# A change to a kernel

A Trainium2 kernel in raw Bass. Each change is traced through the code before it is run; then its result is given, and at the end why.

## The inputs

From the reference program:

~~~python
D_MODEL = 1024
BATCH = 1
SEQ = 512
DEPTH = 1
DEC_BATCH = 8
DEC_SEQ = 4
PAST_LEN = 2048
PAGE_SIZE = 128
N_META = 16
MLA_HEADS = 8
QK_NOPE = 64
QK_ROPE = 32
V_DIM = 64
Q_RANK = 256
KV_RANK = 128
ROPE_THETA = 10000.0
Q_BLOCK = 128
SM_SCALE = (QK_NOPE + QK_ROPE) ** -0.5
ML_HEADS = 4
ML_DH = 128
ML_W = ML_HEADS * ML_DH
CHUNK = 64
MLA_W = MLA_HEADS * V_DIM
MIX_W = MLA_W + ML_W
O_CQ = 0
O_CKV = O_CQ + Q_RANK
O_KR = O_CKV + KV_RANK
O_MQ = O_KR + QK_ROPE
O_MK = O_MQ + ML_W
O_MV = O_MK + ML_W
O_MO = O_MV + ML_W
O_G = O_MO + ML_W
IN_W = O_G + 2 * ML_HEADS
PEER_HEADS = 8
N_KEYS = 128
N_EXPERTS = N_KEYS * N_KEYS
PEER_DQ = 256
PEER_TOPK = 16
PEER_BLOCK = 256
DN_ALPHA = (2.0 * DEPTH) ** 0.25
DN_BETA = (8.0 * DEPTH) ** -0.25
EPS = 1e-5
kernel_name = "hymba_mla_mlstm_peer_step"
~~~

The reference program's inputs, by name, type and shape:

~~~text
x_prompt: float32 [1, 512, 1024]
x_sample: float32 [8, 4, 1024]
cache_ckv: float32 [1, 160, 128, 128]
cache_kpe: float32 [1, 160, 128, 32]
page_table: int32 [8, 16]
state_C: float32 [1, 8, 4, 128, 128]
state_n: float32 [1, 8, 4, 128]
state_m: float32 [1, 8, 4]
meta_tokens: float32 [16, 1024]
ln_in_g: float32 [1024]
ln_in_b: float32 [1024]
w_in: float32 [1, 1024, 2472]
b_gates: float32 [1, 8]
q_norm_g: float32 [1, 256]
w_qb: float32 [1, 256, 768]
kv_norm_g: float32 [1, 128]
w_kvb: float32 [1, 128, 1024]
mh_norm_g: float32 [1, 512]
w_o: float32 [1, 1024, 1024]
ln1_g: float32 [1, 1024]
ln1_b: float32 [1, 1024]
w_pq: float32 [1, 1024, 2048]
sub_keys: float32 [1, 8, 2, 128, 128]
expert_u: float32 [1, 16384, 1024]
expert_v: float32 [1, 16384, 1024]
ln2_g: float32 [1, 1024]
ln2_b: float32 [1, 1024]
~~~

## The kernel

This version passes the check below. Parts that the changes do not touch are left out, as marked.

~~~python
from contextlib import ExitStack
import concourse.bass as bass
from concourse import mybir
ALU = mybir.AluOpType
ACT = mybir.ActivationFunctionType
F32 = mybir.dt.float32
F32R = mybir.dt.float32r
I32 = mybir.dt.int32
U32 = mybir.dt.uint32
AX = mybir.AxisListType.X
D = 1024
KD = D // 128
NS = 32
SB, SS = 8, 4
# ... lines 15 to 17 left out
R = (80, 128, 96, 128, 128)
T = (0, 80, 208, 304, 432)
TI = len(R)
ST = 2
# ... lines 22 to 24 left out
GW = (208, 352)
# ... lines 26 to 28 left out
MH, DH = 4, 128
# ... lines 30 to 32 left out
PH, NK, TOPK = 8, 128, 16
ALPHA = float(2.0 ** 0.25)
BIG = 1e30
SLOTS = PH * TOPK
# ... lines 37 to 39 left out
CH = 32
NCH = GW[1] // CH
FSETS = (NF, SLOTS)
RING = 6
# ... lines 44 to 55 stand in the diff
              smask=SB * NS, lsel=NS, selb=SB, lastb=SB, pmask=1, part=1, part32=1, cos=TI * 16, sin=TI * 16)
VECS = dict(qg=QR, kvg=KVR, mhg=MH * DH, bg=2 * MH, m0=MH)
def offsets(table, at=0):
# ... lines 59 to 65 left out
HID = 5864
LNV = HID + TI * D
FB = LNV + 2 * D
HTA = FB + 7168
HTB = HTA + KD * GW[0]
TT0 = HTB + KD * GW[1]
# ... lines 72 to 78 left out
XB = ZK0 + 3 * 3 * 512
PQ0 = XB + 2 * KD * 512
# ... lines 81 to 85 left out
def build(nc, x, consts, vecs, lnin, ln1, ln2, wts, w_qb, w_uk, w_uv, sub_keys,
          eu, ev, ur, vr, cache, kpet, pages, ct0, nt0,
          o_y, o_ckv, o_kpe, o_c, o_n, o_m, o_cs, o_ns):
    with ExitStack() as ctx:
        lo = ctx.enter_context(nc.sbuf_tensor("lo", [128, BODY], F32))
# ... lines 91 to 96 stand in the diff
        hi = whole.enter_context(nc.sbuf_tensor("hi", [128, TOP - BODY], F32))
        whole.close()
        def view(off, *dims, rows=128, r0=0):
            n = 1
            for d in dims:
                n *= d
            assert off + n <= BODY or off >= BODY, (off, n)
            a = lo[r0:r0 + rows, off:off + n] if off < BODY else hi[r0:r0 + rows, off - BODY:off - BODY + n]
            if len(dims) == 1:
                return a
            if len(dims) == 2:
                return a.rearrange("p (a b) -> p a b", a=dims[0])
            if len(dims) == 3:
                return a.rearrange("p (a b c) -> p a b c", a=dims[0], b=dims[1])
            return a.rearrange("p (a b c d) -> p a b c d", a=dims[0], b=dims[1], c=dims[2])
        def const(name, *dims, rows=128):
            off, n = (CO | VO)[name]
            return view(off, *(dims or (n,)), rows=rows)
# ... lines 115 to 134 left out
        lf, cum, cs = small(TI, MH), small(TI, MH), small(TI, MH)
        mmab = small(TI, 2, MH)
# ... lines 137 to 139 left out
        emm, am, nm = small(TI, MH), small(TI, MH), small(TI, MH)
# ... lines 141 to 144 left out
        cst = small(MH * DH + MH)
        nq, nqs = small(MH, SB, rows=NS), small(MH, rows=NS)
        wss, mlast, mrow = small(MH, rows=NS), small(MH, rows=NS), small(1, rows=NS)
        sR, wsb, aLb = small(MH, SB, rows=NS), small(MH, SB, rows=NS), small(MH * SB)
        nst, numT = small(MH, SB), small(MH, NS)
# ... lines 150 to 153 left out
        hid = view(HID, TI, D)
        lnv = view(LNV, 2, D)
        hT = [view(HTA, KD, GW[0]), view(HTB, KD, GW[1])]
# ... lines 157 to 202 left out
        ct = view(att[1].ct, MH * SB, DH)
# ... lines 204 to 232 left out
        ring = [view(FB + n * D, D) for n in range(RING)]
        FT = FB + RING * D
        idxs = view(FT, 2, SLOTS).bitcast(U32)
        gval, adot, hk = (view(FT + n * 2 * SLOTS, 2, SLOTS) for n in (1, 2, 3))
# ... lines 237 to 242 left out
        stage = [view(XB + n * NK * CH, NK, CH) for n in range(2)]
# ... lines 244 to 250 stand in the diff
        def rounded(name, at, *dims):
# ... lines 252 to 259 left out
        xh = rounded("xh", TT0, KD, GW[1])[:, :, :]
        xl = rounded("xl", TT0 + KD * GW[1], KD, GW[1])[:, :, :]
# ... lines 262 to 272 left out
        def as32(ap):
            return ap.bitcast(F32)
        s = {n: sem(n) for n in (
            "zeroed x0_in x1_in x_in ident_in consts_in ln_in ln1_in ln2_in w_in0 w_in1 uk_in qb_in ct_in sk_in "
            "dve_step act_step var_ready std_ready ln_done ht_ps ht_done z_ps z_done ssq_ready rms_std tok_done tt_ps tt_done "
# ... lines 278 to 296 stand in the diff
        def grp(i):
            return int(i >= ST)
# ... lines 299 to 313 left out
        def bc(ap, axis, n):
            return ap.unsqueeze(axis).broadcast_to(list(ap.shape[:axis]) + [n] + list(ap.shape[axis:]))
        block = ctx.enter_context(nc.Block())
        @block.sync
        def _(sp):
# ... lines 319 to 336 left out
                    sp.dma_start(o_ckv[tile(i), :], z0[0:R[i], i, QR:QR + KVR]).then_inc(s["out_tok"], 16)
                    sp.dma_start(o_kpe[tile(i), :], z0[0:R[i], i, QR + KVR:QR + KVR + ROPE]).then_inc(s["out_tok"], 16)
# ... lines 339 to 356 left out
            sp.wait_ge(s["ln_done"], TI)
# ... lines 358 to 364 stand in the diff
                chunk(n)
                if n == 7:
                    sp.wait_ge(s["ht_ps"], TI + 1)
                    sp.dma_start(hid[NF:128, 0, :], hid[0:NF, 0, :]).then_inc(s["dup_in"], 16)
            for n in range(13, 16):
                chunk(n)
            sp.wait_ge(s["tk_pick"], 2)
            sp.dma_start(wqb, w_qb).then_inc(s["qb_in"], 16)
            sp.dma_start(nst, nt0).then_inc(s["ct_in"], 16)
            def load_pages(b):
                with sp.Fori(0, PAGES // 8) as kq:
                    for r in range(4):
                        row = sp.value_load(pfirst[0:1, bass.ds(kq * 4 + (b * PAGES + r), 1)], min_val=0,
                                            max_val=cache.shape[0] - PAGE)
                        sp.dma_start(cach[b % 2][:, bass.ds(kq * 4 + r, 1), :].rearrange("p a c -> p (a c)"),
# ... lines 380 to 386 stand in the diff
            load_pages(1)
            for b in range(2, SB):
# ... lines 389 to 407 stand in the diff
            def load_u(pair, p):
                sp.dma_start(uraw[p].rearrange("p a d -> p (a d)"), eu[pair]).then_inc(u_in[p], 16)
            def load_v(pair, p):
                sp.dma_start(vraw[p].rearrange("p a d -> p (a d)"), ev[pair]).then_inc(v_in[p], 16)
# ... lines 412 to 447 stand in the diff
            sp.wait_ge(s["f_done"], 2 * sum(FSETS))
            sp.wait_ge(s["y_ps"], NK)
            sp.dma_start(ring[0][0:NF, :], hid[NF:128, 0, :]).then_inc(s["acc_in"], 16)
            for n, i in enumerate((1, 2, 3, 4)):
                sp.wait_ge(s["ln_done"], 2 * TI + n + 1)
                sp.dma_start(o_y[tile(i), :], hid[0:R[i], i, :]).then_inc(s["out_y"], 16)
# ... lines 454 to 457 left out
        def _(pe):
# ... lines 459 to 619 left out
                                 start=False, stop=True, tile_position=(0, 0)).then_inc(s["sm_s"], 1)
            def sm_turn(b):
                pe.wait_ge(s["sm_max"], b + 1)
                nc.tensor.transpose(ps[0:NS, 5, 128:256], smx, ident).then_inc(s["sm_mt"], 1)
            def sm_spread(b):
                pe.wait_ge(s["sm_dg"], b + 1)
                nc.tensor.matmul(ps[:, 5, 256:256 + NS], ones[0:NS, :], smd, start=True, stop=True).then_inc(s["sm_mb"], 1)
# ... lines 627 to 642 left out
                nc.tensor.transpose(ps[:, 7, 0:NS], smo, ident[0:NS, 0:NS]).then_inc(s["sm_t"], 1)
# ... lines 644 to 678 left out
            def old_states():
                pe.wait_ge(s["ct_in"], 32)
                for h in range(MH):
                    for b in range(SB):
                        nc.tensor.matmul(ps[:, 1, h * NS + 4 * b:h * NS + 4 * b + 4], ct[:, h * SB + b, :],
                                         mqT[1][:, h, 4 * b:4 * b + 4], start=True, stop=True)
                for h in range(MH):
# ... lines 686 to 705 stand in the diff
                last.then_inc(s["sst_ps"], 1)
                for b in range(SB):
                    pe.wait_ge(s["vwb_ready"], b + 1)
                    if b >= 2:
                        pe.wait_ge(s["sst_done"], b)
# ... lines 711 to 763 left out
            def expert_queries(g):
                pe.wait_ge(s["sk_in"], 16)
                for hp in range(2 * PH):
# ... lines 767 to 770 left out
                    if hp >= 4:
                        pe.wait_ge(s["pq_done"], b - 3)
                    for k in range(KD):
                        last = nc.tensor.matmul(ps[:, b % 4, 0:GW[g]], wring[:, n % 2, k, (hp % 4) * 128:(hp % 4 + 1) * 128],
                                                hT[g][:, k, :], start=(k == 0), stop=(k == KD - 1))
                    last.then_inc(s["pq_ps"], 1)
                    if hp >= 1:
# ... lines 778 to 784 stand in the diff
                    if i > ST:
                        pe.wait_ge(s["tr_done"], i - ST)
# ... lines 787 to 792 stand in the diff
                        if q >= 4:
                            pe.wait_ge(s["ev_done"], q - 3)
                        for u in range(4):
# ... lines 796 to 801 stand in the diff
                    pe.wait_ge(s["a_done"], n_free)
                for k in range(KD):
                    for a, b in ((uh, xh), (uh, xl), (ul, xh)):
                        last = nc.tensor.matmul(ps[:, 6 + p, 0:GW[1]], a[p][:, k * 128:(k + 1) * 128], b[:, k, :],
                                                start=(k == 0 and b is xh and a is uh), stop=(k == KD - 1 and a is ul))
                last.then_inc(s["s_ps"], 1)
            def down(p, n_h, first, final):
                pe.wait_ge(s["hl_done"], n_h)
                pe.wait_ge(s["vl_done"], n_h)
                for i in GROUPS[1]:
                    for a, b in ((hh, vh), (hh, vl), (hl, vh)):
                        for half in range(2):
                            last = nc.tensor.matmul(ps[0:R[i], 2 * slot(i) + half, :], a[p][:, local(i)],
                                                    b[p][:, half * 512:(half + 1) * 512],
# ... lines 816 to 826 stand in the diff
                if m + 1 < TI:
                    hidden_transposes(m + 1)
                projection(0, *(divmod(m, 2) if m < 8 else (4, m - 8)))
# ... lines 830 to 858 left out
            pe.wait_ge(s["sm_done"], SB)
# ... lines 860 to 863 left out
            mixed(1)
# ... lines 865 to 878 stand in the diff
            def step(ins):
# ... lines 880 to 882 left out
            def copy(out, in_):
                return nc.scalar.activation(out, in_, ACT.Copy)
# ... lines 885 to 1032 left out
            def softmax_exp(i, nh):
                act.wait_ge(s["tk_lin"], i + 1)
                nc.scalar.activation(ex[:, i % 2, 0:nh], cv2[i % 2][:, 0:nh], ACT.Exp).then_inc(s["tk_exp"], 1)
            def fetched_gelu(i):
                act.wait_ge(s["dots_done"], i + 1)
                n = FSETS[i]
                nc.scalar.activation(adot[:, i, 0:n], adot[:, i, 0:n], ACT.Gelu_apprx_tanh).then_inc(s["gg_done"], 1)
            def gates_copy(q):
                act.wait_ge(s["gm_ps"], q + 1)
                c, t = divmod(q, CH // 4)
                if t == 0 and c >= 2:
# ... lines 1044 to 1050 stand in the diff
                    if i > ST:
# ... lines 1052 to 1059 stand in the diff
                act.wait_ge(u_in[p[0]], n_in)
                if n_free is not None:
                    act.wait_ge(s["s_ps"], n_free)
                copy(uh[p[1]], uraw[p[0]][:, p[1], :]).then_inc(s["uh_done"], 1)
            def round_v(p, n_in, n_free):
                act.wait_ge(v_in[p[0]], n_in)
                if n_free is not None:
                    act.wait_ge(s["y_ps"], n_free)
                copy(vh[p[1]], vraw[p[0]][:, p[1], :]).then_inc(s["vh_done"], 1)
            def hidden_gelu(p, n_s, n_free):
                act.wait_ge(s["s_ps"], n_s)
                if n_free is not None:
                    act.wait_ge(s["hl_done"], n_free)
                nc.scalar.activation(ab[:, p, :], ps[:, 6 + p, 0:GW[1]], ACT.Gelu_apprx_tanh).then_inc(s["a_done"], 1)
            def round_hidden(p, n_hd, n_free):
                act.wait_ge(s["hd_done"], n_hd)
# ... lines 1076 to 1091 stand in the diff
                if i:
                    hidden_copies(i - 1)
# ... lines 1094 to 1119 left out
            forget_logs(1)
            attention(ST, TI - 1, samples=True)
# ... lines 1122 to 1150 stand in the diff
        def _(pool):
            nc.gpsimd.memset(view(V_END, HID - V_END), 0.0)
            nc.gpsimd.memset(view(Z0, TI * Z0W), 0.0).then_inc(s["zeroed"], 1)
            def fetch(n, table, i, k):
                if n >= RING:
                    pool.wait_ge(s["f_done"], n - RING + 1)
                nc.gpsimd.indirect_dma_start(ring[n % RING], None, table,
                                             bass.IndirectOffsetOnAxis(idxs[:, i, k:k + 1], 0)).then_inc(r_in[n % RING], 16)
# ... lines 1159 to 1165 left out
            def u_fetches(n0, n1):
                for n in range(n0, n1):
                    i = int(n >= NF)
                    if n in (0, NF):
                        pool.wait_ge(s["tk_pick"], i + 1)
                    fetch(n, ur, i, n - i * NF)
# ... lines 1172 to 1178 stand in the diff
            at = RING
            for b in range(SB):
                u_fetches(at, at + U_SAMPLE)
                at += U_SAMPLE
                if b + 2 < SB:
                    pool.wait_ge(s["sm_o"], b + 1)
# ... lines 1185 to 1205 stand in the diff
            steps = [0]
# ... lines 1207 to 1234 left out
                v.tensor_copy(pidx, pf).then_inc(s["idx_ready"], 1)
# ... lines 1236 to 1319 left out
            def fetched_gates(i):
                dve.wait_ge(s["gg_done"], i + 1)
                n = FSETS[i]
                v.tensor_tensor(hk[:, i, 0:n], adot[:, i, 0:n], gval[:, i, 0:n], ALU.mult)
# ... lines 1324 to 1372 left out
            def ml_tile(i):
# ... lines 1374 to 1439 left out
                v.tensor_scalar(rs4[0:r], mvh[0:r, :, 1], 1e-5, None, ALU.add).then_inc(s["hvar"], 1)
# ... lines 1441 to 1452 left out
                step(v.tensor_tensor(hf, hf, const("mhg", rows=r), ALU.mult))
# ... lines 1454 to 1475 stand in the diff
                step(v.tensor_tensor(nf, nf, aLb, ALU.mult))
                v.tensor_tensor(nf, nf, ps[:, 6, 0:32], ALU.add).then_inc(s["sst_done"], 1)
                def state_values(b):
                    if b >= 2:
                        dve.wait_ge(s["sst_ps"], b)
# ... lines 1481 to 1492 left out
            def sm_max(b):
# ... lines 1494 to 1499 left out
                v.tensor_tensor(smx[0:NS], smx[0:NS], own, ALU.max).then_inc(s["sm_max"], 1)
# ... lines 1501 to 1503 left out
                v.tensor_scalar(smd, ident[0:NS, 0:NS], mrow, None, ALU.mult).then_inc(s["sm_dg"], 1)
# ... lines 1505 to 1515 left out
                v.tensor_reduce(sme, pT[b % 2][:, 0:PAGES, :].rearrange("p g q -> p q g"), AX, ALU.add).then_inc(s["sm_sum"], 1)
# ... lines 1517 to 1519 left out
                v.tensor_scalar(smo, ps[0:NS, 6, 0:KVR], mrow, None, ALU.mult).then_inc(s["sm_div"], 1)
            def sm_out(b):
                dve.wait_ge(s["sm_t"], b + 1)
                v.tensor_copy(olT[1][:, :, 4 * b:4 * b + 4], ps[:, 7, 0:NS].rearrange("p (h t) -> p h t", h=NH)).then_inc(s["sm_done"], 1)
# ... lines 1524 to 1530 left out
                    v.scalar_tensor_tensor(seg, seg, ALPHA, ps[0:r, m % 4, :], ALU.mult, ALU.add).then_inc(s["res_done"], 1)
# ... lines 1532 to 1570 left out
                v.tensor_tensor(cv[:, 0:nh], cv[:, 0:nh], bc(tsum[:, 0:nh], 2, TOPK), ALU.subtract).then_inc(s["tk_lin"], 1)
# ... lines 1572 to 1617 left out
                    v.tensor_copy(idxs[:, i, 0:n], cf[:, 0:n]).then_inc(s["tk_pick"], 1)
# ... lines 1619 to 1642 left out
            def low_u(p, n):
                dve.wait_ge(s["uh_done"], n)
                v.tensor_tensor(ul[p[1]], uraw[p[0]][:, p[1], :], as32(uh[p[1]]), ALU.subtract).then_inc(s["ul_done"], 1)
            def low_v(p, n):
                dve.wait_ge(s["vh_done"], n)
                v.tensor_tensor(vl[p[1]], vraw[p[0]][:, p[1], :], as32(vh[p[1]]), ALU.subtract).then_inc(s["vl_done"], 1)
            def gated(a, n_g, n):
                dve.wait_ge(g_in[a // 4], n_g)
                dve.wait_ge(s["a_done"], n)
                h3 = ab[:, a % 2, :].rearrange("p (c t) -> p c t", c=NCH)
                v.tensor_tensor(h3, h3, gt[a // 4][:, :, a % 4, :], ALU.mult).then_inc(s["hd_done"], 1)
            def low_hidden(p, n):
# ... lines 1655 to 1679 stand in the diff
                    for k in range(LATE * q // 8, LATE * (q + 1) // 8):
# ... lines 1681 to 1688 stand in the diff
                for q in range(8):
                    block_step(j, q, final)
                    for u in range(2):
                        add_rows(j, n, 1, j * 16 + (2 * q + u - 16 * U_LOOP), None if first and n == 0 else done[1])
# ... lines 1693 to 1699 stand in the diff
            dve.wait_ge(s["x0_in"], 16)
# ... lines 1701 to 1736 left out
            for i in GROUPS[1]:
                ml_tile(i)
                dots(at, at + U_TILE)
                at += U_TILE
            new_states()
# ... lines 1742 to 1748 stand in the diff
                at += U_KEYS // 4
# ... lines 1750 to 1780 stand in the diff
            dve.wait_ge(s["y_ps"], NK)
# ... lines 1782 to 1791 left out
def shape_constants():
# ... lines 1793 to 1796 left out
    at = R[0]
    for i in range(1, TI):
        first = NS if i == ST else 0
# ... lines 1800 to 1817 left out
        for name, at in (("lt0", 0), ("ltc", 1), ("lt2", ST)):
# ... lines 1819 to 1872 left out
    eu = a["expert_u"][0].reshape(NK, NK // 2, 2, KD, 128).transpose(1, 4, 2, 3, 0).reshape(NK // 2, 128, 2 * D)
# ... lines 1874 to 1891 left out
        args.append(nc.dram_tensor(name, v.shape, mybir.dt.from_np(v.dtype), kind="ExternalInput").ap())
    for name, shape in outs.items():
        args.append(nc.dram_tensor(name, shape, F32, kind="ExternalOutput").ap())
# ... lines 1895 to 1905 left out
~~~

## The check

Each version is built for the chip and then run in the instruction-level simulator with its race detector on. The run must end, and the outputs must be finite and agree with the reference within bounds. A version can fail by a data race, a semaphore race, a deadlock, NaN or inf, wrong values, a read of memory that it has not written, or a refusal by the build. The simulator fills memory that was never written with NaN and refuses most reads of bytes that still belong to an earlier tile.

## Change 1, to the kernel above

~~~diff
--- before.py
+++ after.py
@@ -44,12 +44,16 @@
 CHUNKS = 11
 LATE = 12
 U_SAMPLE = 4
-U_LAST = 8
-U_TILE = 8
+U_LAST = 16
+U_TILE = 12
 U_STATES = 8
-U_KEYS = 24
+U_KEYS = 40
 U_PRE = SB * U_SAMPLE + PH * U_LAST // 8 + 3 * U_TILE + U_STATES + U_KEYS
-U_LOOP = 8
+U_LOOP = 5
+HS = 24
+HS_GAP = 8
+HS_TURN = 2
+V_EARLY = 6 * HS // 8
 MASKW = [T[i] + R[i] for i in range(TI)]
 MASKO = [sum(MASKW[:i]) for i in range(TI)]
 CONSTS = dict(ident=128, iota=128, ones=128, mask=sum(MASKW), lt0=R[0], ltc=128, lt2=R[ST], sl63=128, sl127=128, sl95=128,
@@ -91,6 +95,7 @@
         ps = ctx.enter_context(nc.psum_tensor("ps", [128, 8, 512], F32))
         def sem(name):
             return ctx.enter_context(nc.semaphore(name))
+        early = nc.dram_tensor("early", [HS // 2, 128, 2, GW[1]], F32, kind="Internal").ap()
         held = nc.dram_tensor("held", [TI - ST, 128, D], F32, kind="Internal").ap()
         gates = nc.dram_tensor("gates", [NCH * NK, NK * CH], F32, kind="Internal").ap()
         whole = ExitStack()
@@ -244,7 +249,10 @@
         SCE = ZONE + 6144
         uraw = [view(at, 2, D) for at in (HTB, ZONE)]
         vraw = [view(ZONE + at, 2, D) for at in (2048, 4096)]
-        ab = view(HTB + 2048, 2, GW[1])
+        ab = view(PQ0, 2, GW[1])
+        ue = [view(TT0 + n * 2 * D, 2, D) for n in range(2)]
+        ae = [view(TT0 + 4 * D + n * GW[1], GW[1]) for n in range(2)]
+        ea = [view(HTA + n * 2 * GW[1], 2, GW[1]) for n in range(2)]
         gt = [view(XB + 4096 + p * NCH * 4 * CH, NCH, 4, CH) for p in range(2)]
         assert SCE + D <= ZT
         placed = [BODY]
@@ -278,19 +286,21 @@
             "q_ps q_done rot_done qrt_ps qrt_done qrc_ready qrs_ps qs_ready ls_abs ls_log lf_ready cum_ps cs_ready "
             "mla_s mla_max mla_exp mla_p mla_tps mla_pt mla_o mla_done "
             "dg_ready dg_ps ml_m ml_w ml_qk ml_int ml_sel ws_lin ws_exp vw_ready cst_ps cst_done ml_p ml_tps ml_pt ml_num ml_h "
-            "hvar hstd ml_gated inter_ps numt_done numi_ps inter_done "
-            "mlast_ps sws_lin sws_exp sel_ready sel_ps wsb_done vwb_ready sst_ps sst_done "
-            "held_out held_in pb_in idx_ready c_in0 c_in1 d_in0 d_in1 sm_s sm_max sm_mt sm_dg sm_mb sm_sub sm_exp sm_sum sm_o sm_div sm_t sm_done "
-            "xm_ps xm_done wo_ps res_done pq_ps pq_done sc_ps sc_done tk_lists tk_lin tk_exp tk_pick dup_in "
+            "hvar hstd ml_gated inter_ps inter_done "
+            "nst_ps sst_lin sws_exp vwb_ready sst_ps sst_done "
+            "held_io pb_in idx_ready c_in0 c_in1 d_in0 d_in1 sm_s sm_max sm_mt sm_dg sm_mb sm_sub sm_exp sm_sum sm_o sm_div sm_t sm_done "
+            "xm_ps xm_done wo_ps res_done pq_ps pq_done sc_ps sc_done tk_lin tk_exp tk_pick dup_in "
             "r_in0 r_in1 r_in2 r_in3 r_in4 r_in5 f_done dots_done gg_done "
             "tr_ps tr_done oh1_done oh2_done gm_ps ev_done gs_in0 gs_in1 "
-            "u_in0 u_in1 v_in0 v_in1 g_in0 g_in1 xh_done xl_done uh_done ul_done vh_done vl_done s_ps a_done hd_done hh_done hl_done "
-            "y_ps acc_in out_tok out_c out_cs out_y").split()}
+            "early_in0 early_in1 es_ps ea_done eo_out0 eo_out1 u_in0 u_in1 v_in0 v_in1 g_in0 g_in1 xh_done xl_done uh_done ul_done vh_done vl_done s_ps a_done hd_done hh_done hl_done "
+            "y_ps acc_in out_tok out_state out_y").split()}
         w_in = [s["w_in0"], s["w_in1"]]
         c_in, d_in = [s[f"c_in{n}"] for n in range(2)], [s[f"d_in{n}"] for n in range(2)]
         r_in = [s[f"r_in{n}"] for n in range(RING)]
         u_in, v_in, g_in = ([s[f"{k}_in0"], s[f"{k}_in1"]] for k in "uvg")
         gs_in = [s["gs_in0"], s["gs_in1"]]
+        early_in = [s["early_in0"], s["early_in1"]]
+        eo_out = [s[f"eo_out{n}"] for n in range(2)]
         ZB, QB, MB, WB, PB = (0, 12), (0, 14), (0, 6), (0, 4), (0, 16)
         NZ, NQ, NX, NW = (12, 16), (14, 15), (6, 7), (4, 6)
         NJ = TI * NH
@@ -358,7 +368,7 @@
             sp.dma_start(lnv, ln1).then_inc(s["ln1_in"], 16)
             chunk(5)
             sp.wait_ge(s["ht_ps"], TI)
-            sp.dma_start(held.rearrange("i p d -> p i d"), hid[:, ST:TI, :]).then_inc(s["held_out"], 16)
+            sp.dma_start(held.rearrange("i p d -> p i d"), hid[:, ST:TI, :]).then_inc(s["held_io"], 16)
             chunk(6)
             tokens_out(0)
             for n in range(7, 13):
@@ -380,7 +390,7 @@
                                      cache[bass.ds(row, PAGE), :])\
                             .then_inc(c_in[b % 2], 16)
             sp.wait_ge(s["idx_ready"], 1)
-            sp.wait_ge(s["held_out"], 16)
+            sp.wait_ge(s["held_io"], 16)
             load_pages(0)
             tokens_out(1)
             sp.wait_ge(s["qs_ready"], 1)
@@ -389,19 +399,18 @@
                 sp.wait_ge(s["sm_o"], b - 1)
                 load_pages(b)
             sp.wait_ge(s["sm_done"], SB)
-            sp.dma_start(hid[:, ST:TI, :], held.rearrange("i p d -> p i d")).then_inc(s["held_in"], 16)
+            sp.dma_start(hid[:, ST:TI, :], held.rearrange("i p d -> p i d")).then_inc(s["held_io"], 16)
             sp.dma_start(lnv, ln1).then_inc(s["ln1_in"], 16)
             sp.wait_ge(s["mla_o"], NJ)
             sp.dma_start(ct, ct0).then_inc(s["ct_in"], 16)
             sp.wait_ge(s["cst_done"], TI)
-            sp.dma_start(o_c, cst[:, 0:512]).then_inc(s["out_c"], 16)
-            sp.dma_start(o_n, cst[:, 512:516]).then_inc(s["out_c"], 16)
-            sp.dma_start(o_m.rearrange("(i p) h -> p i h", p=128), mmab[:, :, 1, :]).then_inc(s["out_c"], 16)
+            sp.dma_start(o_c, cst[:, 0:512]).then_inc(s["out_state"], 16)
+            sp.dma_start(o_n, cst[:, 512:516]).then_inc(s["out_state"], 16)
+            sp.dma_start(o_m.rearrange("(i p) h -> p i h", p=128), mmab[:, :, 1, :]).then_inc(s["out_state"], 16)
             sp.wait_ge(s["sst_done"], SB + 1)
-            sp.dma_start(o_cs, ct).then_inc(s["out_cs"], 16)
-            sp.dma_start(o_ns, nst).then_inc(s["out_cs"], 16)
-            sp.wait_ge(s["out_c"], 48)
-            sp.wait_ge(s["out_cs"], 32)
+            sp.dma_start(o_cs, ct).then_inc(s["out_state"], 16)
+            sp.dma_start(o_ns, nst).then_inc(s["out_state"], 16)
+            sp.wait_ge(s["out_state"], 80)
             for n in range(16, 22):
                 chunk(n)
             table = gates.rearrange("(c e) (b t) -> e c b t", c=NCH, t=CH)
@@ -412,36 +421,68 @@
             def load_gates(quad, p):
                 sp.dma_start(gt[p].rearrange("p c b t -> p c (b t)"),
                              table[:, :, bass.ds(quad * 4, 4), :].rearrange("e c b t -> e c (b t)")).then_inc(g_in[p], 16)
-            sp.wait_ge(s["xl_done"], 1)
+            def load_early_u(pair):
+                sp.dma_start(ue[pair % 2].rearrange("p a d -> p (a d)"), eu[pair]).then_inc(early_in[pair % 2], 16)
+            def store_early(b):
+                sp.wait_ge(s["ea_done"], b + 1)
+                sp.dma_start(early[b // 2, :, b % 2, :], ae[b % 2]).then_inc(eo_out[b % 2], 16)
+                if b % 2 and b // 2 + 2 < HS // 2:
+                    load_early_u(b // 2 + 2)
+            def load_early_a(pair):
+                sp.dma_start(ea[pair % 2], early[pair]).then_inc(early_in[pair % 2], 16)
             sp.wait_ge(s["out_tok"], 32 * TI)
-            load_u(0, 0)
+            sp.wait_ge(s["xm_done"], MB[1] + NX[1])
+            load_early_u(0)
+            load_early_u(1)
+            for b in range(HS_GAP + HS_TURN):
+                store_early(b)
             for c in range(NCH):
+                if c < (HS - HS_GAP - HS_TURN) // 2:
+                    store_early(HS_GAP + HS_TURN + 2 * c)
+                    store_early(HS_GAP + HS_TURN + 2 * c + 1)
                 if c == (T[TI - 1] - S0) // CH + 1:
                     sp.wait_ge(s["oh2_done"], (T[TI - 1] - S0) // 4 + 1)
                     load_v(0, 0)
-                    load_u(1, 1)
+                    load_u(HS // 2 + 1, 1)
                     sp.dma_start(lnv, ln2).then_inc(s["ln2_in"], 16)
+                    for n in range(2):
+                        sp.wait_ge(eo_out[n], 8 * HS)
+                    load_early_a(0)
+                    load_early_a(1)
                 sp.wait_ge(s["ev_done"], CH // 4 * (c + 1))
                 sp.dma_start(gates[c * NK:(c + 1) * NK, :], stage[c % 2].rearrange("p e t -> p (e t)")).then_inc(gs_in[c % 2], 16)
             load_v(1, 1)
             sp.wait_ge(gs_in[0], 16 * ((NCH + 1) // 2))
             sp.wait_ge(gs_in[1], 16 * (NCH // 2))
-            for p in range(2):
-                load_gates(p, p)
+            for q in range(2):
+                load_gates(q, q)
+            for b in range(HS):
+                if b % 2 == 0:
+                    if b // 2 + 2 < HS // 2:
+                        sp.wait_ge(s["hd_done"], b + 2)
+                        load_early_a(b // 2 + 2)
+                    sp.wait_ge(s["vl_done"], b + 2)
+                    load_v(b // 2 + 2, b // 2 % 2)
+                if b % 4 == 3:
+                    sp.wait_ge(s["hd_done"], b + 1)
+                    load_gates(b // 4 + 2, b // 4 % 2)
+                if b == 6:
+                    sp.wait_ge(s["xl_done"], 1)
+                    load_u(HS // 2, 0)
             def refill(j, q):
                 if q % 2 == 0:
                     sp.wait_ge(s["ul_done"], j * 8 + (q + 2))
-                    load_u(j * 4 + (q // 2 + 2), q // 2 % 2)
-                    sp.wait_ge(s["vl_done"], j * 8 + (q + 2))
-                    load_v(j * 4 + (q // 2 + 2), q // 2 % 2)
+                    load_u(j * 4 + (HS // 2 + q // 2 + 2), q // 2 % 2)
+                    sp.wait_ge(s["vl_done"], j * 8 + (HS + q + 2))
+                    load_v(j * 4 + (HS // 2 + q // 2 + 2), q // 2 % 2)
                 if q % 4 == 3:
-                    sp.wait_ge(s["hd_done"], j * 8 + (q + 1))
-                    load_gates(j * 2 + (q // 4 + 2), q // 4)
-            with sp.Fori(0, NK // 8 - 1) as j:
+                    sp.wait_ge(s["hd_done"], j * 8 + (HS + q + 1))
+                    load_gates(j * 2 + (HS // 4 + q // 4 + 2), q // 4)
+            with sp.Fori(0, (NK - HS) // 8 - 1) as j:
                 for q in range(8):
                     refill(j, q)
             for q in range(0, 4, 2):
-                sp.wait_ge(s["ul_done"], NK - 8 + q + 2)
+                sp.wait_ge(s["ul_done"], NK - HS - 8 + q + 2)
                 load_u(NK // 2 - 2 + q // 2, q // 2)
                 sp.wait_ge(s["vl_done"], NK - 8 + q + 2)
                 load_v(NK // 2 - 2 + q // 2, q // 2)
@@ -686,20 +727,20 @@
                     last = nc.tensor.matmul(ps[0:NS, 1, 256 + h * SB:256 + (h + 1) * SB], mqT[1][:, h, 0:NS], nst[:, h, :],
                                             start=True, stop=True)
                 last.then_inc(s["inter_ps"], 1)
-                pe.wait_ge(s["numt_done"], 1)
+                pe.wait_ge(s["inter_done"], 1)
                 for h in range(MH):
                     last = nc.tensor.transpose(ps[0:NS, 3, h * 128:(h + 1) * 128], numT[:, h, :], ident)
-                last.then_inc(s["numi_ps"], 1)
-                pe.wait_ge(s["inter_done"], 1)
+                last.then_inc(s["inter_ps"], 1)
+                pe.wait_ge(s["inter_done"], 2)
             def new_states():
                 pe.wait_ge(s["cst_done"], TI)
                 pe.wait_ge(s["ml_gated"], TI)
                 nc.tensor.matmul(ps[0:NS, 7, 8:8 + MH], const("lsel", rows=NS), mmab[0:NS, ST, 0, :],
-                                 start=True, stop=True).then_inc(s["mlast_ps"], 1)
-                pe.wait_ge(s["sel_ready"], 1)
+                                 start=True, stop=True).then_inc(s["nst_ps"], 1)
+                pe.wait_ge(s["sst_lin"], 2)
                 nc.tensor.matmul(ps[:, 7, 16:48], ones[0:NS, :], sR.rearrange("p h b -> p (h b)"),
-                                 start=True, stop=True).then_inc(s["sel_ps"], 1)
-                pe.wait_ge(s["wsb_done"], 1)
+                                 start=True, stop=True).then_inc(s["nst_ps"], 1)
+                pe.wait_ge(s["sst_lin"], 3)
                 for h in range(MH):
                     last = nc.tensor.matmul(ps[:, 6, h * SB:(h + 1) * SB], zk[0:NS, 0, h * 128:(h + 1) * 128], wsb[:, h, :],
                                             start=True, stop=True)
@@ -778,7 +819,20 @@
                         keys(b - 1)
                 keys(PB[g] + 2 * PH - 1)
                 pe.wait_ge(s["sc_done"], PB[g] + 2 * PH)
+            def early_up(n0, n1):
+                for n in range(n0, n1):
+                    b, k = divmod(n, KD)
+                    if k == 0:
+                        pe.wait_ge(early_in[b // 2 % 2], 16 * (b // 4 + 1))
+                        if b >= 2:
+                            pe.wait_ge(s["ea_done"], b - 1)
+                    last = nc.tensor.matmul(ps[:, 5 + 2 * (b % 2), 0:GW[1]], ue[b // 2 % 2][:, b % 2, k * 128:(k + 1) * 128],
+                                            hT[1][:, k, :], start=(k == 0), stop=(k == KD - 1))
+                    if k == KD - 1:
+                        last.then_inc(s["es_ps"], 1)
             def gate_products():
+                at = HS_GAP * KD
+                early_up(0, at)
                 for i in GROUPS[1]:
                     r = R[i]
                     pe.wait_ge(s["tk_pick"], i + 1)
@@ -787,6 +841,9 @@
                     for n in range(3):
                         last = nc.tensor.transpose(ps[:, 6, n * r:(n + 1) * r], pick[0:r, n, :], ident[0:r, 0:r])
                     last.then_inc(s["tr_ps"], 1)
+                    if i == ST:
+                        early_up(at, at + HS_TURN * KD)
+                        at += HS_TURN * KD
                     for q in range((T[i] - S0) // 4, (T[i] - S0 + r) // 4):
                         pe.wait_ge(s["oh1_done"], q + 1)
                         pe.wait_ge(s["oh2_done"], q + 1)
@@ -796,6 +853,9 @@
                             last = nc.tensor.matmul(ps[:, q % 4, u * NK:(u + 1) * NK], oh1[q % 3][:, u, :], oh2[q % 3][:, u, :],
                                                     start=True, stop=True)
                         last.then_inc(s["gm_ps"], 1)
+                        if at < HS * KD:
+                            early_up(at, at + 2)
+                            at += 2
             def up(p, n_u, n_free):
                 pe.wait_ge(s["ul_done"], n_u)
                 if n_free is not None:
@@ -816,11 +876,11 @@
                                                     start=(first and a is hh and b is vh), stop=(final and a is hl),
                                                     skip_group_check=True)
                 last.then_inc(s["y_ps"], 1)
-            def eight(j, first=False, final=False):
+            def eight(j, final=False):
                 for q in range(8):
                     if not (final and q >= 6):
                         up(q % 2, j * 8 + (q + 3), j * 8 + (q + 1))
-                    down(q % 2, j * 8 + (q + 1), first and q == 0, final and q == 7)
+                    down(q % 2, j * 8 + (HS + q + 1), False, final and q == 7)
             pe.wait_ge(s["ident_in"], 16)
             hidden_transposes(0)
             for m in range(NZ[0]):
@@ -865,14 +925,17 @@
             output(1)
             expert_queries(1)
             gate_products()
-            pe.wait_ge(s["xl_done"], 1)
             pe.wait_ge(s["ev_done"], GW[1] // 4)
-            up(0, 1, None)
-            up(1, 2, None)
-            eight(0, first=True)
-            with pe.Fori(1, NK // 8 - 1) as j:
+            pe.wait_ge(s["ea_done"], HS)
+            for b in range(HS):
+                if b == HS - 2:
+                    pe.wait_ge(s["xl_done"], 1)
+                if b >= HS - 2:
+                    up(b % 2, b + 3 - HS, None)
+                down(b % 2, b + 1, b == 0, False)
+            with pe.Fori(0, (NK - HS) // 8 - 1) as j:
                 eight(j)
-            eight(NK // 8 - 1, final=True)
+            eight((NK - HS) // 8 - 1, final=True)
         @block.scalar
         def _(act):
             steps = [0]
@@ -1044,7 +1107,16 @@
                     act.wait_ge(gs_in[c % 2], 16 * (c // 2))
                 copy(stage[c % 2][:, :, 4 * t:4 * t + 4].rearrange("p e t -> p t e"),
                      ps[:, q % 4, :].rearrange("p (t e) -> p t e", t=4)).then_inc(s["ev_done"], 1)
+            def early_gelu(b):
+                act.wait_ge(s["es_ps"], b + 1)
+                if b >= 2:
+                    act.wait_ge(eo_out[b % 2], 16 * (b // 2))
+                nc.scalar.activation(ae[b % 2], ps[:, 5 + 2 * (b % 2), 0:GW[1]], ACT.Gelu_apprx_tanh).then_inc(s["ea_done"], 1)
             def gate_products():
+                for b in range(HS_GAP):
+                    early_gelu(b)
+                    if b == 3:
+                        softmax_exp(ST, PH)
                 for i in GROUPS[1]:
                     r = R[i]
                     act.wait_ge(s["tr_ps"], slot(i) + 1)
@@ -1052,8 +1124,14 @@
                         act.wait_ge(s["oh1_done"], (T[i] - S0) // 4)
                         act.wait_ge(s["oh2_done"], (T[i] - S0) // 4)
                     copy(ohT[:, :, 0:r], ps[:, 6, 0:3 * r].rearrange("p (n t) -> p n t", n=3)).then_inc(s["tr_done"], 1)
+                    if i == ST:
+                        for b in range(HS_GAP, HS_GAP + HS_TURN):
+                            early_gelu(b)
                     for q in range((T[i] - S0) // 4, (T[i] - S0 + r) // 4):
                         gates_copy(q)
+                        b = HS_GAP + HS_TURN + q // 4
+                        if q % 4 == 3 and b < HS:
+                            early_gelu(b)
                         if i + 1 < TI and q == (T[i] - S0) // 4 + 8:
                             softmax_exp(i + 1, PH)
             def round_u(p, n_in, n_free):
@@ -1076,16 +1154,16 @@
                 if n_free is not None:
                     act.wait_ge(s["y_ps"], n_free)
                 copy(hh[p], ab[:, p, :]).then_inc(s["hh_done"], 1)
-            def eight(j, first=False, final=False):
+            def eight(j, final=False):
                 for q in range(8):
                     a, b, c = (q + 1) % 8, (q + 3) % 8, (q + 1) // 8
                     if not (final and q == 7):
-                        hidden_gelu(a % 2, j * 8 + (q + 2), None if first and q == 0 else j * 8 + q)
+                        hidden_gelu(a % 2, j * 8 + (q + 2), j * 8 + (HS + q))
                     if not (final and q >= 5):
                         round_u((b // 2 % 2, b % 2), j * 32 + (16 * (b // 4 + 1) + 32 * ((q + 3) // 8)), j * 8 + (q + 2))
                     if not (final and q == 7):
-                        round_hidden(a % 2, j * 8 + (q + 2), None if first and q == 0 else j * 8 + q)
-                        round_v((a // 2 % 2, a % 2), j * 32 + (16 * (a // 4 + 1) + 32 * c), None if first and q == 0 else j * 8 + q)
+                        round_hidden(a % 2, j * 8 + (HS + q + 2), j * 8 + (HS + q))
+                        round_v((a // 2 % 2, a % 2), j * 32 + (4 * HS + 16 * (a // 4 + 1) + 32 * c), j * 8 + (HS + q))
             act.wait_ge(s["zeroed"], 1)
             for i in range(TI):
                 root(i, i)
@@ -1122,29 +1200,34 @@
             attention(TI - 1, TI)
             for i in GROUPS[1]:
                 ml_tile(i)
-            act.wait_ge(s["sws_lin"], 1)
+            act.wait_ge(s["sst_lin"], 1)
             nc.scalar.activation(wss, wss, ACT.Exp).then_inc(s["sws_exp"], 1)
             mixed(1)
             output_norms(1)
             expert_queries(1)
             fetched_gelu(0)
-            copy(xh, hT[1]).then_inc(s["xh_done"], 1)
-            softmax_exp(ST, PH)
             gate_products()
             act.wait_ge(gs_in[0], 16 * ((NCH + 1) // 2))
-            for n in range(3):
-                round_u((n // 2, n % 2), 16, n - 1 if n == 2 else None)
-                if n == 1:
-                    hidden_gelu(0, 1, None)
+            round_v((0, 0), 16, None)
             round_hidden(0, 1, None)
-            round_v((0, 0), 16, None)
-            eight(0, first=True)
-            with act.Fori(1, U_LOOP) as j:
+            for b in range(HS):
+                if b + 1 >= HS:
+                    hidden_gelu((b + 1) % 2, b + 2 - HS, b)
+                if b + 3 >= HS:
+                    m = b + 3 - HS
+                    round_u((m // 2 % 2, m % 2), 16 * (m // 4 + 1), m - 1 if m >= 2 else None)
+                a = b + 1
+                round_hidden(a % 2, a + 1, a - 1 if a >= 2 else None)
+                round_v((a // 2 % 2, a % 2), 16 * (a // 4 + 1), a - 1 if a >= 2 else None)
+                if b == 1:
+                    act.wait_ge(s["es_ps"], HS)
+                    copy(xh, hT[1]).then_inc(s["xh_done"], 1)
+            with act.Fori(0, U_LOOP) as j:
                 eight(j)
             fetched_gelu(1)
-            with act.Fori(U_LOOP, NK // 8 - 1) as j:
+            with act.Fori(U_LOOP, (NK - HS) // 8 - 1) as j:
                 eight(j)
-            eight(NK // 8 - 1, final=True)
+            eight((NK - HS) // 8 - 1, final=True)
             for n, i in enumerate((1, 2, 3, 4, 0)):
                 root(i, 2 * TI + n)
         @block.gpsimd
@@ -1172,7 +1255,7 @@
             u_fetches(0, RING)
             pool.wait_ge(s["idx_ready"], 1)
             pool.wait_ge(s["tk_pick"], 2)
-            pool.wait_ge(s["held_out"], 16)
+            pool.wait_ge(s["held_io"], 16)
             load_pages(0)
             pool.wait_ge(s["qs_ready"], 1)
             load_pages(1)
@@ -1185,21 +1268,24 @@
                     load_pages(b + 2)
             u_fetches(at, U_PRE)
             n = U_PRE
+            for b in range(V_EARLY):
+                fetch(n, vr, 0, b)
+                n += 1
             for j in range(U_LOOP):
                 for k in range(LATE):
                     fetch(n, ur, 1, U_PRE - NF + LATE * j + k)
                     n += 1
                     if k % 2:
-                        fetch(n, vr, 0, (LATE // 2) * j + k // 2)
+                        fetch(n, vr, 0, V_EARLY + (LATE // 2) * j + k // 2)
                         n += 1
-            for j in range(NK // 8 - U_LOOP):
+            for j in range(NK // 16):
                 for q in range(8):
                     fetch(n, vr, 1, 16 * j + 2 * q)
                     n += 1
                     fetch(n, vr, 1, 16 * j + 2 * q + 1)
                     n += 1
                     if q % 4 == 3:
-                        fetch(n, vr, 0, (LATE // 2) * U_LOOP + 2 * j + q // 4)
+                        fetch(n, vr, 0, V_EARLY + (LATE // 2) * U_LOOP + 2 * j + q // 4)
                         n += 1
         @block.vector
         def _(dve):
@@ -1454,22 +1540,22 @@
                 v.tensor_tensor(zo[0:r, n, :], zo[0:r, n, :], hf, ALU.mult).then_inc(s["ml_gated"], 1)
             def old_states():
                 dve.wait_ge(s["inter_ps"], 1)
-                v.tensor_copy(numT, ps[:, 1, 0:128].rearrange("p (h t) -> p h t", h=MH)).then_inc(s["numt_done"], 1)
+                v.tensor_copy(numT, ps[:, 1, 0:128].rearrange("p (h t) -> p h t", h=MH)).then_inc(s["inter_done"], 1)
                 step(v.tensor_tensor(nq, ps[0:NS, 1, 256:288].rearrange("p (h b) -> p h b", h=MH),
                                      bc(const("selb", rows=NS), 1, MH), ALU.mult))
                 v.tensor_reduce(nqs, nq, AX, ALU.add)
-                dve.wait_ge(s["numi_ps"], 1)
+                dve.wait_ge(s["inter_ps"], 2)
                 step(v.tensor_copy(numi, ps[0:NS, 3, :].rearrange("p (h v) -> p h v", h=MH)))
                 v.tensor_copy(numT[0:1, 0, 0:1], numT[0:1, 0, 0:1]).then_inc(s["inter_done"], 1)
             def new_states():
-                dve.wait_ge(s["mlast_ps"], 1)
+                dve.wait_ge(s["nst_ps"], 1)
                 step(v.tensor_copy(mlast, ps[0:NS, 7, 8:8 + MH]))
-                v.tensor_tensor(wss, cs[0:NS, ST, :], mlast, ALU.subtract).then_inc(s["sws_lin"], 1)
-                v.tensor_tensor(sR, bc(am[0:NS, ST, :], 2, SB), bc(const("lastb", rows=NS), 1, MH), ALU.mult).then_inc(s["sel_ready"], 1)
+                v.tensor_tensor(wss, cs[0:NS, ST, :], mlast, ALU.subtract).then_inc(s["sst_lin"], 1)
+                v.tensor_tensor(sR, bc(am[0:NS, ST, :], 2, SB), bc(const("lastb", rows=NS), 1, MH), ALU.mult).then_inc(s["sst_lin"], 1)
                 dve.wait_ge(s["sws_exp"], 1)
-                v.tensor_tensor(wsb, bc(wss, 2, SB), bc(const("selb", rows=NS), 1, MH), ALU.mult).then_inc(s["wsb_done"], 1)
-                dve.wait_ge(s["wsb_done"], 1)
-                dve.wait_ge(s["sel_ps"], 1)
+                v.tensor_tensor(wsb, bc(wss, 2, SB), bc(const("selb", rows=NS), 1, MH), ALU.mult).then_inc(s["sst_lin"], 1)
+                dve.wait_ge(s["sst_lin"], 3)
+                dve.wait_ge(s["nst_ps"], 2)
                 step(v.tensor_copy(aLb, ps[:, 7, 16:48]))
                 nf = nst.rearrange("p h b -> p (h b)")
                 dve.wait_ge(s["sst_ps"], 1)
@@ -1655,25 +1741,39 @@
                 dve.wait_ge(s["hh_done"], n)
                 v.tensor_tensor(hl[p], ab[:, p, :], as32(hh[p]), ALU.subtract).then_inc(s["hl_done"], 1)
             NU = sum(FSETS)
+            U_AT = U_PRE + V_EARLY
             def late_dot(j, k, col):
-                dve.wait_ge(r_in[k % RING], j * 48 + (16 * (U_PRE // RING) + 16 * (k // RING + 1)))
+                dve.wait_ge(r_in[k % RING], j * 48 + (16 * (U_AT // RING) + 16 * (k // RING + 1)))
                 v.tensor_tensor_reduce(ring[k % RING], ring[k % RING], hid[:, 1, :], 1.0, 0.0, ALU.mult, ALU.add, dlate[:, col:col + 1])\
                     .then_inc(s["f_done"], 1)
             def add_rows(j, k, i, col, before):
-                dve.wait_ge(r_in[k % RING], j * 48 + (16 * (U_PRE // RING) + 16 * (k // RING + 1)))
+                dve.wait_ge(r_in[k % RING], j * 48 + (16 * (U_AT // RING) + 16 * (k // RING + 1)))
                 if before is not None:
-                    dve.wait_ge(s["f_done"], j * 18 + (U_PRE + before))
+                    dve.wait_ge(s["f_done"], j * 18 + (U_AT + before))
                 v.scalar_tensor_tensor(hid[:, i, :], ring[k % RING], hk[:, i, bass.ds(col, 1)], hid[:, i, :], ALU.mult, ALU.add)\
                     .then_inc(s["f_done"], 1)
+            def early_add(k):
+                n = U_PRE + k
+                dve.wait_ge(r_in[n % RING], 16 * (n // RING + 1))
+                if k:
+                    dve.wait_ge(s["f_done"], n)
+                v.scalar_tensor_tensor(hid[:, 0, :], ring[n % RING], hk[:, 0, k:k + 1], hid[:, 0, :], ALU.mult, ALU.add)\
+                    .then_inc(s["f_done"], 1)
+            def early_gated(b):
+                dve.wait_ge(g_in[b // 4 % 2], 16 * (b // 8 + 1))
+                dve.wait_ge(early_in[b // 2 % 2], 4 * HS + 16 * (b // 4 + 1))
+                v.tensor_tensor(ab[:, b % 2, :].rearrange("p (c t) -> p c t", c=NCH),
+                                ea[b // 2 % 2][:, b % 2, :].rearrange("p (c t) -> p c t", c=NCH),
+                                gt[b // 4 % 2][:, :, b % 4, :], ALU.mult).then_inc(s["hd_done"], 1)
             def block_step(j, q, final):
                 a, b = (q + 1) % 8, (q + 3) % 8
                 if not (final and q == 7):
-                    gated(a, j * 16 + 16 * ((q + 1) // 8 + 1), j * 8 + (q + 2))
+                    gated(a, j * 16 + (2 * HS + 16 * ((q + 1) // 8 + 1)), j * 8 + (q + 2))
                 if not (final and q >= 5):
                     low_u((b // 2 % 2, b % 2), j * 8 + (q + 4))
                 if not (final and q == 7):
-                    low_hidden(a % 2, j * 8 + (q + 2))
-                    low_v((a // 2 % 2, a % 2), j * 8 + (q + 2))
+                    low_hidden(a % 2, j * 8 + (HS + q + 2))
+                    low_v((a // 2 % 2, a % 2), j * 8 + (HS + q + 2))
             def eight_dots(j, first=False):
                 for q in range(8):
                     block_step(j, q, False)
@@ -1681,8 +1781,8 @@
                         n = k + k // 2
                         late_dot(j, n, k)
                         if k % 2:
-                            add_rows(j, n + 1, 0, j * (LATE // 2) + k // 2, None if first and k == 1 else n - 1)
-                dve.wait_ge(s["f_done"], j * 18 + (U_PRE + 17))
+                            add_rows(j, n + 1, 0, j * (LATE // 2) + (V_EARLY + k // 2), None if first and k == 1 else n - 1)
+                dve.wait_ge(s["f_done"], j * 18 + (U_AT + 17))
                 v.tensor_copy(adot[:, 1, bass.ds(j * LATE + (U_PRE - NF), LATE)], dlate)
             def eight_adds(j, first=False, final=False):
                 n, done = 0, [-2, 0]
@@ -1693,7 +1793,7 @@
                         n += 1
                         done[1] = n
                     if q % 4 == 3:
-                        add_rows(j, n, 0, j * 2 + (LATE // 2 * U_LOOP - 2 * U_LOOP + q // 4), None if first and q == 3 else done[0])
+                        add_rows(j, n, 0, j * 2 + (V_EARLY + LATE // 2 * U_LOOP - 2 * U_LOOP + q // 4), None if first and q == 3 else done[0])
                         n += 1
                         done[0] = n
             dve.wait_ge(s["zeroed"], 1)
@@ -1742,7 +1842,7 @@
             dots(at, at + U_STATES)
             at += U_STATES
             dve.wait_ge(s["ln1_in"], 32)
-            dve.wait_ge(s["held_in"], 16)
+            dve.wait_ge(s["held_io"], 32)
             output(1)
             for q0 in range(0, 16, 4):
                 dots(at, at + U_KEYS // 4)
@@ -1750,31 +1850,45 @@
                 dve.wait_ge(s["sc_done"], PB[1] + q0 + 4)
                 for i in GROUPS[1]:
                     best_keys(i, q0)
-            dve.wait_ge(s["xh_done"], 1)
-            v.tensor_tensor(xl, hT[1], as32(xh), ALU.subtract).then_inc(s["xl_done"], 1)
             choose(ST)
             for i in GROUPS[1]:
                 if i > ST:
                     choose(i)
                     onehots(i - 1, 28, 32)
             onehots(TI - 1, 0, 32)
-            fetched_gates(0)
-            low_u((0, 0), 1)
-            low_u((0, 1), 2)
-            gated(0, 16, 1)
-            low_u((1, 0), 3)
+            dve.wait_ge(s["gm_ps"], GW[1] // 4)
+            early_gated(0)
             low_hidden(0, 1)
             low_v((0, 0), 1)
+            fetched_gates(0)
+            for b in range(HS):
+                a = b + 1
+                if a < HS:
+                    early_gated(a)
+                else:
+                    gated(0, 2 * HS + 16, 1)
+                if b + 3 >= HS:
+                    m = b + 3 - HS
+                    low_u((m // 2 % 2, m % 2), m + 1)
+                low_hidden(a % 2, a + 1)
+                low_v((a // 2 % 2, a % 2), a + 1)
+                if b == 2:
+                    dve.wait_ge(s["xh_done"], 1)
+                    for n in range(2):
+                        dve.wait_ge(eo_out[n], 8 * HS)
+                    v.tensor_tensor(xl, hT[1], as32(xh), ALU.subtract).then_inc(s["xl_done"], 1)
+                for k in range(6 * (b % 8) // 8 + 6 * (b // 8), 6 * (b % 8 + 1) // 8 + 6 * (b // 8)):
+                    early_add(k)
             eight_dots(0, first=True)
             with dve.Fori(1, U_LOOP) as j:
                 eight_dots(j)
-            dve.wait_ge(s["f_done"], U_PRE + 18 * U_LOOP)
+            dve.wait_ge(s["f_done"], U_AT + 18 * U_LOOP)
             v.tensor_scalar(hid[:, 1, :], hid[:, 1, :], ALPHA, None, ALU.mult).then_inc(s["dots_done"], 1)
             fetched_gates(1)
             eight_adds(U_LOOP, first=True)
-            with dve.Fori(U_LOOP + 1, NK // 8 - 1) as j:
+            with dve.Fori(U_LOOP + 1, (NK - HS) // 8 - 1) as j:
                 eight_adds(j)
-            eight_adds(NK // 8 - 1, final=True)
+            eight_adds((NK - HS) // 8 - 1, final=True)
             dve.wait_ge(s["f_done"], 2 * NU)
             dve.wait_ge(s["ln2_in"], 16)
             layer_norm(hid[:, 1, :], 1, 2 * TI)
~~~

### Trace

1. Hunks in order.
- Constants: U_LAST, U_TILE, U_KEYS and U_LOOP change; HS=24, HS_GAP=8, HS_TURN=2, V_EARLY=18 are new.
- DRAM `early`. `ab` moves to PQ0. New SBUF views: `ue` and `ae` (TT0 region), `ea` (HTA).
- Semaphores merged: `held_io`, `inter_done`/`inter_ps`, `nst_ps`, `sst_lin`, `out_state`. Added: `early_in*`, `es_ps`, `ea_done`, `eo_out*`.
- SP: early loads and stores, shifted refills.
- PE: `early_up` into banks 5 and 7, new `down` prologue.
- ACT: `early_gelu`, new prologue. Pool: early `vr` fetches. DVE: merged waits, `early_gated`, `early_add`, shifted counts.

2. Fetch arithmetic. `hid[0:NF]` to `hid[NF:128]` gives NF=64, so FSETS=(64,128). U_PRE = 32+16+36+8+40 = 132, and LATE*U_LOOP = 60, giving 192 u rows. Set 0 v rows: 18+30+2*8 = 64. Set 1: 16*8 = 128. Total 384 = `2 * sum(FSETS)`. U_AT=150 and 132 both divide by RING=6, so `16 * (U_AT // RING) + 16 * (k // RING + 1)` with 48 per trip stays aligned. Last columns: set 0 at j=12, q=7 is 24+18+30-10+1 = 63; set 1 is 192+15-80 = 127. These agree.

3. Is hid[:,0] ordered between `early_add(17)` and the first `add_rows`, whose `before` is None? Early add 17 is issued at b=23, since its range is 17..18. Next, `block_step(0,0)` issues `gated` (hd_done 26), then `low_hidden` waits hh_done 26, which ACT raises only after hd_done 26. VectorE's queue is strict FIFO, and that round trip follows add 17. Within the early adds, `dve.wait_ge(s["f_done"], n)` demands the preceding count explicitly. For k=0, hk comes from `fetched_gates(0)`; the b=0 and b=1 waits on hh_done 2 and 3 stand between. It closes.

4. Merged semaphores. `held_io`: the second DMA is issued after the wait for 16 and sm_done, so 16 has one source and 32 means both. `out_state` is awaited only at 80, all five DMAs. `sst_lin`: 1 is wss, 2 is sR, 3 is wsb, all from VectorE in order; ACT waits 1, PE 2 then 3. `nst_ps` 1 and 2 both come from PE, the second behind sst_lin 2. `inter_ps`/`inter_done` alternate 1,1,2,2. No printed wait is left with an old name. Twelve names vanish and ten appear, so the semaphore budget is not pushed further.

5. Early loads into ue. Pairs 0 and 1 load after xm_done 13 and out_tok. `store_early(1)` waits ea_done 2, then loads pair 2 into ue[0]. Blocks 0 and 1 were read by PE before es_ps 2, which precedes ea_done 2, so no overwrite of live data. PE waits `16 * (b // 4 + 1)`: b=4 needs 32 on early_in[0], b=22 (pair 11) needs 96 on early_in[1]. Six loads per semaphore give 96 = 4*HS, the base in `early_gated`. An increment cannot stand in for another, because each next load of a slot follows consumption. TT0's earlier tenants and the exact PQ0/HTA neighbours are left out; their lifetimes cannot be checked directly.

6. Does the early pipeline deadlock? ACT gap: gelu(2) needs eo_out[0]≥16, supplied by `store_early(0)` after ea_done 1. SP stores ten first; numbers 8 and 9 need gelu after tr_done for ST, which needs `choose(ST)` on VectorE, which needs tk_exp from `softmax_exp(ST, PH)` at b==3. ACT reaches that without stores beyond block 1. PE's gap ends before the transposes, with no dependence on gates.
In the q loop PE adds two matmuls per q: block 10 ends at q=3, block 23 at q=55, total 80+112 = 192 = HS*KD. ACT calls gelu(10) at q=3 and gelu(23) at q=55. SP at c=0 stores 10 and 11 (q=3, 7), then waits ev_done 8. q=16 needs gs_in[0] 16, already possible. c=6 stores 22 and 23. It closes.

7. PSUM. Early banks are 5 and 7; transposes use 6, gates 0..3. PE reuses bank 5 at b after ea_done b-1, the reader of block b-2. Entering the gap follows `sc_done` complete. `down` over banks 0..5 follows ev_done 88 and ea_done 24; `up(1)` in bank 7 follows too. Bank 6's last transpose copy precedes the one-hots, hence gm_ps. The Trainium skill (PSUM page) guards by bank and quadrant, and these waits do that. The moving width of 352 is below 512, and fp32 operands are ordinary.

8. ae, xh and xl. ue spans TT0..+4096, ae +4096..+4800; xh is 0..2816, xl 2816..5632. ACT writes xh after `es_ps` HS, when PE has read all ue. VectorE writes xl after xh_done and both eo_out at 192 (12 stores each), so ae stores have landed. `load_u(HS // 2, 0)` over hT[1] waits xl_done. ab no longer sits in HTB over hT[1].

9. ea round trip. At c=8 SP waits both eo_out at 192, then loads pairs 0 and 1. The DRAM write has completed by the full count, as the Trainium skill (DMA page) requires. Reload of pair b//2+2 waits hd_done b+2. HTA holds 1664; ea takes 1408. `early_gated(0)` writes ab at PQ0 only after gm_ps 88, which ends PE's one-hot reads.

10. Prologue by hand. ACT b=0: round_hidden(1, 2, None), round_v pair 0. b=1: block 2 waits y_ps 1, the down of block 0. b=21: round_u m=0; DVE low_u 1; PE at b=22 issues up(0,1), s_ps 1. ACT b=23: hidden_gelu(0,1,23), ab[0] freed by block 22; round_u m=2 waits s_ps 1; round_hidden waits hd_done 25, from `gated(0, 64, 1)`. DVE's b=23 gated waits a_done 1, issued first by ACT. No cycle. ab[a%2] rewritten by `early_gated(a)` follows low_hidden of a-2, which waited hh_done. Could the xl wait at DVE b==2 block ACT b==1? ACT needs only hd_done 3, raised at DVE b=1. It closes.

11. Gates and refills. g_in: block 24 is quad 6, slot 0, fourth load, 64. SP's b=23 loads quad 7; refill q=3, j=0 loads quad 8 at hd_done 28; the last is quad 31. V: b=22 loads pair 13; refill starts at 14. U: pairs 12 and 13, then 14 on; final 62 and 63 wait ul_done 98 and 100. up totals 2+104-2 = 104 = NK-HS; y_ps totals 24+104 = 128 = NK.

12. Weighing. Every printed count, loop bound and cross-engine chain closes. The riskiest access is the reuse of TT0 by ue/ae while xh/xl follow; `act.wait_ge(s["es_ps"], HS)` and the eo_out waits close its later side, and xm_done with out_tok stands on the earlier side, whose tenants are unseen. The residual risk is a race over a left-out overlay at TT0, PQ0 or HTA. The forecast is a pass.

Verdict before the run: it passes the check (chance of passing: 77 in 100).

### Result

The version passed the check.

## Why change 1 passed

A near version failed with a data race:

~~~text
RaceCondition: Single-core race (core 0)
READ(lo) without proper synchronization with prior op WRITE(lo) that updates r_in0 to 400, but this READ only waited on r_in0 >= 384. The prior op is SDMA packets on SWDGE queue 0 (qPoolDynamic) engines 0,1,2,3,4,5,6,7,8,9,10,11,12,13,14,15 (#240 on engine 0).
Prior Instruction I-8325 :  PL DMACopy out=[dt.float32@lo_set+13032:[[24680, 128], [1, 1024]]] in=[dt.float32@vr_set:[[1024, 16384], [1, 1024]], dt.uint32@lo_set+19194:[[24680, 128], [1, 1]], R[Pool_last_index_8323]] queue=qPoolDynamic mode=Copy oob_is_err=True cce_op=AluOpType.bypass single_packet=False ant_dge_precooked=False  update:S[r_in0]+=16
[cut]
~~~

From that version to this one:

~~~diff
--- before.py
+++ after.py
@@ -45,5 +45,5 @@
 LATE = 12
 U_SAMPLE = 4
-U_LAST = 8
+U_LAST = 16
 U_TILE = 12
 U_STATES = 8
~~~

The delicate point is the ring accounting, because the late readers count fetches in whole ring turns. `late_dot` and `add_rows` read `ring[k % RING]` and wait for `16 * (U_AT // RING) + 16 * (k // RING + 1)`. Pool, however, uses `ring[n % RING]` with the running number n. The two agree only when U_AT is a multiple of RING, 6. With `U_LAST = 16`, U_PRE is 32+16+36+8+40 = 132 and U_AT is 150 = 25*6, so k=0 is fetch 150 in slot 0, and its wait is 416, that fetch's own count.

With `U_LAST = 8`, U_PRE is 124 and U_AT is 142, which leaves 4 over. The wait for k=0 becomes 16*23+16 = 384, met by fetch 138. Fetch 144, the 25th in slot 0, raises r_in0 to 400. It is the first `vr` fetch of the loop that alternates `ur` and `vr`, as the message's `vr_set` says. The reader is likely `late_dot` at j=0, k=0. The rule comes from the code; the missed wait comes from the message.

The same line also completes the rows: 132+60 = 192 u rows and 384 fetches, against 184 and 376 (not run that far). The kernel before the change had U_PRE 96, also a multiple of 6.

On a chip. No chip run of this version is shown, and a pass in the simulator leaves that open.

The trace in hindsight. Step 2 decided it: it counted U_PRE 132, U_AT 150, both divisible by 6, and 384 fetches, which is exactly what the near version breaks. Step 12 ranked the TT0 overlay as riskiest instead, which the near run does not bear on.

Step 10 is false in "ACT needs only hd_done 3": at b=1 ACT also waits y_ps 1, v_in[1] 16 and, before `copy(xh, hT[1])`, es_ps 24. PE's early products, its block 0 `down` and the earlier loads supply these without the xl step, so the conclusion stands.

Steps 5, 7 and 12 left the earlier tenants of TT0, PQ0 and HTA and the use of banks 5 and 7 before the gap to left-out lines. The pass settles these for the simulator only.

To carry over. When a change alters how many fetches precede a loop that indexes a ring from zero, check that the new start count is a multiple of the ring size and that the row totals still match the final wait.
